# A change to a kernel

A Trainium2 kernel in raw Bass. Each change is traced through the code before it is run; then its result is given, and at the end why.

## The inputs

From the reference program:

~~~python
D_MODEL = 1024
BATCH = 1
SEQ = 512
DEPTH = 1
EPS = 1e-6
POOL_WINDOWS = (2, 4, 8, 16)
POOL_GROUPS = 4
POOL_WIDTH = D_MODEL // 2
POOL_GROUP_DIM = POOL_WIDTH // POOL_GROUPS
DN_HEADS = 8
DN_HEAD_DIM = 128
DN_WIDTH = DN_HEADS * DN_HEAD_DIM
CONV_WIDTH = 4
CHUNK = 64
PEER_HEADS = 8
N_KEYS = 128
N_EXPERTS = N_KEYS * N_KEYS
PEER_TOPK = 16
PEER_HALF = 128
PEER_QUERY_DIM = 2 * PEER_HALF
PEER_BLOCK = 64
SPLIT_POINTS = (
    POOL_WIDTH,
    POOL_WIDTH + 3 * DN_WIDTH,
    POOL_WIDTH + 4 * DN_WIDTH,
    POOL_WIDTH + 4 * DN_WIDTH + DN_HEADS,
    POOL_WIDTH + 4 * DN_WIDTH + 2 * DN_HEADS,
    POOL_WIDTH + 4 * DN_WIDTH + 2 * DN_HEADS + D_MODEL,
)
IN_COLS = POOL_WIDTH + 4 * DN_WIDTH + 2 * DN_HEADS + 2 * D_MODEL
SSD_HEADS = 16
SSD_HEAD_DIM = 64
SSD_INNER = SSD_HEADS * SSD_HEAD_DIM
SSD_GROUPS = 2
SSD_STATE = 128
SSD_CONV = 4
SSD_SCAN_CHUNK = CHUNK
CONV_DIM = SSD_INNER + 2 * SSD_GROUPS * SSD_STATE
SB_HEADS = 16
SB_HEAD_DIM = 64
SB_BLOCK = 128
def setup_inputs(seed=0):
    out = dict(first_inputs(seed))
    for name, value in second_inputs(seed + 1).items():
        if name != "x":
            out[name + "_2"] = value
    return out
def setup_inputs(seed=0):
    import zlib
    import numpy as np
    out = dict(_drawn_inputs(seed))
    spreads = {}
    factors = {'b_gate_2': 8.0, 'conv_b_2': 3.309}
    for name, (base, spread) in spreads.items():
        noise = np.random.default_rng([zlib.crc32(name.encode()), seed]).standard_normal(out[name].shape)
        drawn = base * np.exp(spread * noise) if base else spread * noise
        out[name] = __import__('jax').numpy.asarray(drawn.astype(out[name].dtype))
    for name, factor in factors.items():
        out[name] = (out[name] * factor).astype(out[name].dtype)
    return out
~~~

## The kernel

This version passes the check below. Parts that the changes do not touch are left out, as marked.

~~~python
from contextlib import ExitStack, contextmanager
import numpy as np
import concourse.bass as bass
from concourse import mybir
ALU = mybir.AluOpType
ACT = mybir.ActivationFunctionType
AX = mybir.AxisListType
F32 = mybir.dt.float32
F32R = mybir.dt.float32r
U32 = mybir.dt.uint32
P = 128
D = 1024
S = 512
DC = D // P
TT = S // P
# ... lines 16 to 22 left out
N_KEYS = 128
SSD_HEADS = 16
SB_HEADS = 16
LEVELS = 7
N_PROJ1 = 36
N_MERGE = 32
N_OUT = 8
N_QUERY = 16
# ... lines 31 to 38 stand in the diff
for _name, _n in (("mix_norm", 8), ("ffn_norm", 8), ("pre2", 8), ("pool_scale", 4), ("conv1", 24 * TAPS),
                  ("dn_norm", 1), ("conv2", 12 * TAPS), ("conv2_b", 12), ("ssd_norm", 8), ("gate2_b", 16),
                  ("d_skip", 8)):
    _col(_name, _n)
N_COLS = sum(w for _, w in COLS.values())
PAGE = 2048
SBUF_FROM = 16512
MISC, RAW_AT, SPLIT_AT, X_AT, R = 0, 6, 14, 22, 38
H_AT = R + 57
N_PAGES = R + 65
class Program:
    def __init__(self, nc, io):
        self.nc, self.io = nc, io
        self.base = 0
# ... lines 53 to 55 left out
    def at(self, name, page, shape, dt=F32):
        self.names += 1
        assert page + int(np.prod(shape[1:])) * 4 / PAGE <= N_PAGES, (name, page, shape)
        return self.nc.alloc_sbuf_tensor_at(f"{name}_{self.names}", list(shape), dt,
                                            offset=SBUF_FROM + int(page * PAGE))
    def const(self, name, shape, dt=F32):
        at = self.consts_end
# ... lines 63 to 68 left out
    def sem(self, name):
        self.names += 1
        return self.nc.alloc_semaphore(f"{name}_{self.names}")
    def run(self, stage, *args, **kw):
        before = self.nc.snapshot_sems()
        result = stage(self, *args, **kw)
        self.nc.clear_and_free_semaphores(self.nc.allocated_since(before))
        self.nc.all_engine_barrier()
        return result
    def col(self, name, i=0):
        at = COLS[name][0] + i
        return self.cols[:, at:at + 1]
@contextmanager
def steps(eng, start, end, step):
    with eng.Fori(start // step, end // step) as k:
        yield k * step
def stream_load(g, sp, n):
    base = g.base
    n = min(n, g.total - RAW - base)
    if n <= 0:
        return
    with steps(sp, 0, n, RAW) as i:
        for j in range(RAW):
            sp.wait_ge(g.high_split, i + (base + j + 1))
            sp.wait_ge(g.low_split, i + (base + j + 1))
            sp.dma_start(g.raw[:, j, :], g.io["stream"][i + (base + RAW + j)]).then_inc(g.raw_loaded[j], 16)
def split_high(g, act, i, j, slots=2):
    t = g.base + j
    act.wait_ge(g.raw_loaded[t % RAW], 4 * i + 16 * (t // RAW + 1))
    act.wait_ge(g.tile_used, i + (t + 3 - slots))
    act.activation(g.high[t % slots], g.raw[:, t % RAW, :], ACT.Copy).then_inc(g.high_split, 1)
def split_low(g, dve, i, j, slots=2):
    t = g.base + j
    dve.wait_ge(g.raw_loaded[t % RAW], 4 * i + 16 * (t // RAW + 1))
    dve.wait_ge(g.high_split, i + (t + 1))
    dve.tensor_tensor(g.low[t % slots], g.raw[:, t % RAW, :], g.high[t % slots], ALU.subtract).then_inc(g.low_split, 1)
def tile_done(g, eng, i, j):
    eng.wait_ge(g.tile_used, i + (g.base + j + 3))
def mm_columns(g, pe, t, out, chunks=DC, x=None):
    xh, xl = x or (g.xh, g.xl)
    hi, lo = g.high[t % 2], g.low[t % 2]
# ... lines 110 to 113 left out
        last = pe.matmul(out, lo[:, w], xh[:, c, :], start=False, stop=(c == chunks - 1))
# ... lines 115 to 118 left out
    g.xh = g.at("xh", X_AT, [P, DC, S], F32R)
    g.xl = g.at("xl", X_AT + 8, [P, DC, S], F32R)
    g.raw = g.at("raw", RAW_AT, [P, RAW, TILE])
    hl = g.at("split", SPLIT_AT, [P, 2, 2, TILE], F32R)
    g.high = [hl[:, s, 0, :] for s in range(2)]
    g.low = [hl[:, s, 1, :] for s in range(2)]
# ... lines 125 to 131 left out
    g.last_row = g.const("last_row", [P, P])
# ... lines 133 to 137 left out
    g.low_split = g.sem("low_split")
    g.tile_used = g.sem("tile_used")
# ... lines 140 to 144 left out
        def _(sp):
            sp.dma_start(g.h[:, :, :], io["x"].rearrange("(t p) d -> p t d", p=P)).then_inc(rows_loaded, 16)
            for j in range(RAW):
                sp.dma_start(g.raw[:, j, :], io["stream"][j]).then_inc(g.raw_loaded[j], 16)
            sp.wait_ge(rows_loaded, 16)
        @block.scalar
        def _(act):
            act.dma_start(g.cols[:, :], io["cols"]).then_inc(cols_loaded, 16)
            act.dma_start(g.heads[:, :], io["heads"]).then_inc(heads_loaded, 16)
            act.sem_inc(g.tile_used, 2)
            for j in range(2):
                split_high(g, act, 0, j)
            act.wait_ge(cols_loaded, 16)
            act.wait_ge(heads_loaded, 16)
        @block.vector
        def _(dve):
            for j in range(2):
                split_low(g, dve, 0, j)
# ... lines 163 to 210 left out
        rows = g.at("rows", R + 2, [P, TT, D])
# ... lines 212 to 221 left out
        summed, rooted, scaled, turned, columned, high, low = (
            g.sem(x) for x in ("summed", "rooted", "scaled", "turned", "columned", "x_high", "x_low"))
# ... lines 224 to 227 left out
            def _(sp):
                if first_weight is not None:
                    sp.dma_start(wn[:, :], first_weight).then_inc(norm_loaded, 16)
                if rows_to is not None:
                    sp.wait_ge(scaled, TT)
                    sp.dma_start(rows_to.rearrange("(t p) d -> p t d", p=P), g.h[:, :, :]).then_inc(norm_loaded, 16)
                    sp.wait_ge(norm_loaded, 32)
                if small:
                    sp.dma_start(ws[:, :, 0:m], small[0]).then_inc(small_loaded, 16)
# ... lines 237 to 303 left out
def project(g, act_buf, n_tiles, plain, conv=None, conv_bias=None):
    nc = g.nc
    with ExitStack() as stack:
        out = g.banks(stack, 4, "proj")
        pre = g.at("pre", R + 40, [P, 2, 3 + S])
        mixed = g.at("conv", R + 43, [P, 2, S])
# ... lines 310 to 316 stand in the diff
                stream_load(g, sp, n_tiles)
            @block.tensor
            def _(pe):
                with steps(pe, 0, n_tiles, 4) as i:
                    for j in range(4):
                        pe.wait_ge(g.low_split, i + (base + j + 1))
                        pe.wait_ge(read, i + j)
                        mm_columns(g, pe, base + j, out[j][:, :]).then_inc(g.tile_used, 1)
            @block.scalar
# ... lines 326 to 337 stand in the diff
                    with steps(act, n_plain, n_tiles, 4) as i:
                        for j in range(4):
                            split_high(g, act, i, j + 2)
                            tile_done(g, act, i, j)
                            act.wait_ge(done, i + (j + 1 - n_plain))
                            act.activation(pre[:, j % 2, 3:], out[j][:, :], ACT.Copy).then_inc(read, 1)
                            act.wait_ge(done, i + (j + 3 - n_plain))
# ... lines 345 to 376 left out
XA, Z, Q, K, V = 0, 4, 12, 20, 28
def delta_rows(g, act_buf, rows_ps):
    nc = g.nc
    g.rows = g.at("rows", R + 62, [P, S])
# ... lines 381 to 383 left out
    sq = g.at("sq", R + 56, [P, 2, S])
    neg_a = g.const("neg_a", [P, 1])
    g.sum_c = g.const("sum_c", [P, HEADS, TT])
    g.beta_c = g.const("beta_c", [P, HEADS, TT])
    g.nbeg_c = g.const("nbeg_c", [P, HEADS, TT])
    g.left_c = g.const("left_c", [P, HEADS, TT])
    g.last_c = g.const("last_c", [P, HEADS, TT])
    eg = g.const("eg", [P, HEADS, TT])
    cleared, squared, summed, root, soft, turned, copied, spread, tail = (g.sem(x) for x in (
# ... lines 393 to 476 left out
    def tile(name, page):
        return g.at(name, page, [P, TT, P])
# ... lines 479 to 593 left out
                                pe.matmul(ps(s, 1)[:, c, :], b["st"][:, :], b["qg"][:, c, :], start=True, stop=False)
# ... lines 595 to 631 left out
                        pool.tensor_tensor(b["dec"][:, :, :], b["dec"][:, :, :],
                                           g.upto[:, :].unsqueeze(1).to_broadcast([P, TT, P]),
                                           ALU.mult).then_inc(m["masked"], 1)
# ... lines 635 to 656 left out
                        dve.tensor_scalar(per(b["sel"]), g.rows[:, :], g.head_mask[:, bass.ds(i + s, 1)], None,
                                          ALU.mult).then_inc(m["selected"], 1)
# ... lines 659 to 663 left out
                            ins = dve.tensor_scalar(b["dec"][:, c, :], ps(s, 0)[:, c, :],
                                                    g.sum_c[:, bass.ds(h, 1), c], 0.0, ALU.subtract, ALU.min)
# ... lines 666 to 682 left out
                        dve.tensor_tensor(per(b["attn"]), banks[s][3][:, :], per(b["dec"]),
                                          ALU.mult).then_inc(m["attended"], 1)
# ... lines 685 to 716 left out
                                dve.tensor_copy(b["st"][:, :], ps(s, 0)[:, c, :]).then_inc(m["state_added"], 1)
# ... lines 718 to 726 left out
    sq = g.at("sq", R + 52, [P, 2, S])
# ... lines 728 to 731 left out
    squared, summed, root, spread, normed, gated, high, low = (g.sem(x) for x in (
        "squared", "summed", "root", "spread", "normed", "gated", "y_high", "y_low"))
# ... lines 734 to 795 left out
    count = g.at("count", R + 33, [P, 2, pad])
    head = g.at("head", R + 34, [P, pad])
    loaded, counted, step, mixed, scaled, high, low = (g.sem(x) for x in (
        "pool_w_loaded", "counted", "window_step", "mixed", "pool_scaled", "p_high", "p_low"))
# ... lines 800 to 804 left out
            def _(sp):
                sp.dma_start(w[:, :, :], g.io["pool_w"]).then_inc(loaded, 16)
            @block.gpsimd
            def _(pool):
                pool.iota(count[:, 0, :], pattern=[[1, pad]], base=1, channel_multiplier=0,
                          allow_small_or_imprecise_dtypes=True).then_inc(counted, 1)
# ... lines 811 to 842 left out
            def _(pe):
                pe.wait_ge(loaded, 16)
                for q in range(n_groups):
                    pe.wait_ge(pooled_done, q + 1)
                    pe.matmul(banks[q][:, :], w[:, q, :], pooled[:, q, :], start=True, stop=True).then_inc(mixed, 1)
            @block.scalar
            def _(act):
                for q in range(n_groups):
                    act.wait_ge(scaled, q + 1)
                    act.activation(g.ph[:, q, :], y[:, q, :], ACT.Copy).then_inc(high, 1)
def merge(g, a, a_chunks, b, rows_from, bias=None):
    nc, base = g.nc, g.base
    g.mh = g.at("mh", R + 20, [P, DC, S], F32R)
    g.ml = g.at("ml", R + 28, [P, DC, S], F32R)
    gate = g.at("gate", R + 52, [P, 2, S])
    m = g.at("merged", R + 54, [P, 3, S])
    gated, first, second, both, high, low = (g.sem(x) for x in (
        "gated", "a_gated", "b_gated", "merged", "m_high", "m_low"))
    rows = g.sem("rows_loaded")
# ... lines 862 to 865 left out
            def _(sp):
                sp.dma_start(g.h[:, :, :], rows_from.rearrange("(t p) d -> p t d", p=P)).then_inc(rows, 16)
                stream_load(g, sp, N_MERGE)
                sp.wait_ge(rows, 16)
# ... lines 870 to 919 left out
    nc, base = g.nc, g.base
    banks = g.banks(stack, 2 * TT, "out")
    last = base + N_OUT == g.total
# ... lines 923 to 926 left out
        def _(sp):
            stream_load(g, sp, N_OUT)
# ... lines 929 to 944 left out
        def _(act):
            for c in range(N_OUT - 2 * last):
                split_high(g, act, 0, c + 2)
        @block.vector
        def _(dve):
            for c in range(N_OUT - 2 * last):
                split_low(g, dve, 0, c + 2)
            if not last:
                for q in range(2 * TT):
                    dve.wait_ge(done, q + 1)
                    rows = g.h[:, q // 2, q % 2 * 512:q % 2 * 512 + 512]
                    dve.tensor_tensor(rows, rows, banks[q][:, :], ALU.add).then_inc(added, 1)
    g.base += N_OUT
    return banks
def past(eng, sem, count, passed):
    eng.wait_ge(sem, count)
    eng.sem_inc(passed, 1)
# ... lines 962 to 978 left out
def peer_scores(g):
    nc, base = g.nc, g.base
# ... lines 981 to 993 left out
    with ExitStack() as stack:
        qb = g.banks(stack, 4, "query")
        sb = g.banks(stack, 4, "score")
        with nc.Block() as block:
            @block.sync
            def _(sp):
                sp.dma_start(keys[:, :, :], g.io["keys"]).then_inc(keys_loaded, 16)
                stream_load(g, sp, N_QUERY)
# ... lines 1002 to 1020 left out
            def _(act):
                act.sem_inc(s_read, 3)
                with steps(act, 0, N_QUERY, 4) as i:
                    for j in range(4):
                        split_high(g, act, i, j + 2)
                        tile_done(g, act, i, j)
                        act.wait_ge(scored, i + (j + 1))
                        act.activation(query[:, j % 2, :], qb[j][:, :], ACT.Copy).then_inc(q_read, 1)
            @block.vector
            def _(dve):
                dve.sem_inc(scored, 2)
                with steps(dve, 0, N_QUERY, 4) as i:
                    for j in range(4):
# ... lines 1034 to 1045 left out
                        dve.wait_ge(picked, per_tile * i + per_tile * (j + 1))
                        dve.tensor_copy(g.vals[:, :, bass.ds(i + j, 1), :].rearrange("p t o k -> p t (o k)"),
                                        best[:, s, :, :]).then_inc(kept, 1)
# ... lines 1049 to 1062 stand in the diff
    best = g.at("best", R + 14, [P, HEADS, TOPK])
    where = g.at("where", R + 14.25, [P, HEADS, TOPK], U32)
    part = g.at("part", R + 14.5, [P, 2, hk], U32)
# ... lines 1066 to 1069 left out
    ready, counted, picked, step, grown, turned, kept, hot_made = (g.sem(x) for x in (
# ... lines 1071 to 1076 left out
    with ExitStack() as stack:
        bank = g.banks(stack, 1, "turned")[0]
        down = g.banks(stack, 4, "down")
        activated = g.sem("activated")
        PER = EARLY // TT
# ... lines 1082 to 1087 stand in the diff
                    for j in range(2 * PER):
                        split_low(g, pool, i, j + 2)
            @block.sync
            def _(sp):
                stream_load(g, sp, EARLY)
# ... lines 1093 to 1117 left out
            def _(dve):
                dve.wait_ge(counted, 1)
                with steps(dve, 0, TT, 1) as t:
# ... lines 1121 to 1155 left out
                    dve.tensor_tensor(heads(res[:, 2, :]), heads(res[:, 2, :]),
                                      total[:, 1, :].unsqueeze(2).to_broadcast([P, HEADS, TOPK]),
                                      ALU.mult).then_inc(step, 1)
                    dve.wait_ge(turned, t + 1)
                    for r, out in enumerate((g.first, g.second, g.gate)):
                        dve.tensor_copy(out[:, bass.ds(t * P, P)], bank[:, r * P:r * P + P]).then_inc(kept, 1)
    g.base += EARLY
# ... lines 1163 to 1169 stand in the diff
    hot2 = g.at("hot2", R + 21, [P, 4, QUAD, N_KEYS])
    hot1 = g.at("hot1", R + 25, [P, 4, QUAD, N_KEYS])
# ... lines 1172 to 1178 stand in the diff
        banks = g.banks(stack, 4, "gates")
        with nc.Block() as block:
            @block.gpsimd
            def _(pool):
                pool.sem_inc(product, 4)
                with steps(pool, 0, S // QUAD, 4) as i:
                    pool.wait_ge(second_made, i)
                    pool.tensor_copy(now[:, :], g.second[:, bass.ds(i * QUAD, 4 * QUAD)]).then_inc(now_read, 1)
                    pool.wait_ge(now_read, i // 4 + 1)
                    for j in range(4):
# ... lines 1189 to 1194 left out
                        ins.then_inc(second_made, 1)
            @block.vector
            def _(dve):
                with steps(dve, 0, S // QUAD, 4) as i:
                    for j in range(4):
                        dve.wait_ge(product, i + (j + 1))
                        for k in range(QUAD):
# ... lines 1202 to 1208 stand in the diff
                        ins.then_inc(first_made, 1)
            @block.tensor
            def _(pe):
                with steps(pe, 0, S // QUAD, 4) as i:
# ... lines 1213 to 1218 stand in the diff
                                            start=True, stop=True)
# ... lines 1220 to 1236 stand in the diff
                    for s in range(2):
                        sp.wait_ge(read, i * quads + ((s + 1) * quads + 4))
                        sp.dma_start(g.gates[i + s], stage[s][:, :, :]).then_inc(stored[s], 16)
                for s in range(2):
                    sp.wait_ge(stored[s], 16 * n_groups // 2)
def up_free(n, n_up, n_banks):
    before = n - n_banks if n >= n_banks else max(m for m in range(n_up) if m % n_banks == n) - n_up
    return n_banks + before + 1
def mm_up(g, pe, out, wh, wl, pair, q):
    rows = slice(q // 2 * P, q // 2 * P + P)
    for k in range(2):
        e = 2 * pair + k
        last = mm_rows(g, pe, g.high[e], g.low[e], out, wh[:, e, rows], wl[:, e, rows], q % 2, k == 0, k == 1)
# ... lines 1250 to 1256 left out
def peer_early(g):
    nc, base = g.nc, g.base
    SL, B, UP = 4, 4, 6
    four_slots(g)
    gate = g.at("gate", R, [P, S // GROUP, B, GROUP])
# ... lines 1262 to 1267 left out
    with ExitStack() as stack:
        up = g.banks(stack, UP, "up")
        with nc.Block() as block:
# ... lines 1271 to 1295 left out
            def _(act):
                def high(b, j):
# ... lines 1298 to 1352 left out
def peer_experts(g):
    nc, base = g.nc, g.base
    SL, B, UP = 4, 4, 6
# ... lines 1356 to 1358 left out
    gate = g.at("gate", R, [P, S // GROUP, B, GROUP])
# ... lines 1360 to 1365 left out
    with ExitStack() as stack:
        down = g.banks(stack, 2, "down")
        up = g.banks(stack, UP, "up")
        with nc.Block() as block:
# ... lines 1370 to 1383 left out
            def _(pe):
                with steps(pe, 0, n_blocks, B) as b:
                    i = 2 * b
                    for j in range(B):
                        pe.wait_ge(g.low_split, i + (base + j + 1))
                        pe.wait_ge(activated, b + (j + 1))
                        hi, lo = g.high[j], g.low[j]
# ... lines 1391 to 1425 left out
            def _(dve):
                dve.sem_inc(weighed, 2)
                dve.sem_inc(added, UP)
                with steps(dve, 0, n_blocks, B) as b:
# ... lines 1430 to 1440 left out
                    for pair in range(2):
                        for t in ((6, 7), (8, 9))[pair]:
                            split_low(g, dve, i, t, SL)
                        for q in range(halves):
# ... lines 1445 to 1449 left out
                            rows = g.h[:, q // 2, q % 2 * 512:q % 2 * 512 + 512]
                            dve.tensor_tensor(rows, rows, up[n % UP][:, :], ALU.add).then_inc(added, 1)
# ... lines 1452 to 1472 stand in the diff
        last_ps = g.banks(stack, 1, "last")[0]
        with nc.Block() as block:
            @block.scalar
            def _(act):
                act.activation(neg_a[:, :], g.heads[:, 2:3], ACT.Exp).then_inc(rate, 1)
                act.wait_ge(soft, 2)
                act.activation(t[:, :], v[:, :], ACT.Abs).then_inc(soft, 1)
# ... lines 1480 to 1489 left out
            def _(pe):
                pe.wait_ge(soft, 12)
                for c in range(TT):
                    pe.transpose(cols_ps[:, c * P:c * P + 64], g.rows[:, c * P:c * P + P], g.ident[0:64, 0:64])\
                      .then_inc(turned, 1)
                pe.wait_ge(tail, 2)
                pe.matmul(last_ps[:, 0:TT * nh], g.last_row[:, :], g.sum_c[:, :, :].rearrange("p h c -> p (h c)"),
                          start=True, stop=True).then_inc(spread, 1)
            @block.vector
            def _(dve):
# ... lines 1500 to 1515 left out
                dve.tensor_copy(g.sum_c[:, :, :], cols[:, 0:nh, :]).then_inc(tail, 1)
                dve.tensor_copy(g.dt_c[:, :, :], cols[:, 32:32 + nh, :]).then_inc(tail, 1)
                dve.wait_ge(tail, 3)
                dve.tensor_tensor(g.left_c[:, :, :], last_ps[:, 0:TT * nh].rearrange("p (h c) -> p h c", c=TT),
                                  g.sum_c[:, :, :], ALU.subtract).then_inc(tail, 1)
                dve.wait_ge(tail, 5)
# ... lines 1522 to 1547 stand in the diff
        xb, sb, yb = g.banks(stack, 3, "ssd")
# ... lines 1549 to 1554 stand in the diff
                    if q:
                        pe.wait_ge(m["scores_read"], q)
                        pe.wait_ge(m["b_read"], q)
# ... lines 1558 to 1564 left out
                def spread(n):
                    pe.wait_ge(m["selected"], 2 * n + 2)
                    pe.wait_ge(m["diffed"], 2 * n)
                    for s in range(2):
                        pe.matmul(wide[s][:, :], g.ones[0:SSD_HEADS, :], sel[s][:, :], start=True,
                                  stop=True).then_inc(m["spread"], 1)
                def turn(n):
                    pe.wait_ge(m["x_copied"], n + 1)
                    pe.wait_ge(m["x_scaled"], 2 * n)
                    for c in range(TT):
                        last = pe.transpose(chunks(xb)[:, c, :], x[:, c, :], g.ident[:, :])
                    last.then_inc(m["x_turned"], 1)
                def states(n, q):
                    pe.wait_ge(m["x_scaled"], 2 * n + 2)
                    for c in range(TT - 1):
                        last = pe.matmul(chunks(sb)[:, c, :], b_rows[q][:, c, :], xleft[:, c, :], start=True,
                                         stop=True)
                    last.then_inc(m["states_made"], 1)
                def output(n):
# ... lines 1584 to 1587 left out
                    for s in range(2):
                        half = slice(64 * s, 64 * s + 64)
                        for c in range(TT):
                            last = pe.matmul(chunks(yb)[half, c, :], xdt[:, c, half], attn[s][:, c, :],
                                             start=True, stop=(c == 0))
                            if c:
# ... lines 1594 to 1622 stand in the diff
                    act.wait_ge(m["spread"], 2 * n + 2)
                    for s in range(2):
                        act.activation(flat(grown[s]), wide[s][:, :], ACT.Exp).then_inc(m["exp_made"], 1)
# ... lines 1626 to 1639 stand in the diff
                    for s in range(2):
                        dve.tensor_scalar(sel[s][:, :], g.rows[0:SSD_HEADS, :],
                                          g.head_mask[0:SSD_HEADS, bass.ds(2 * n + s, 1)], None,
                                          ALU.mult).then_inc(m["selected"], 1)
                def decays(n, first=False):
# ... lines 1645 to 1653 left out
                def prepare(n, q, last=False):
# ... lines 1655 to 1670 left out
                    dve.tensor_copy(st[:, 0, :], chunks(sb)[:, 0, :]).then_inc(m["states_added"], 1)
# ... lines 1672 to 1683 left out
                def finish_y(n):
                    dve.wait_ge(m["y_made"], n + 1)
                    dve.scalar_tensor_tensor(out=y[:, :], in0=act_buf[:, bass.ds(n + SX, 1), :]
                                             .rearrange("p o s -> p (o s)"),
                                             scalar=g.cols[:, bass.ds(n + COLS["d_skip"][0], 1)], in1=yb[:, :],
                                             op0=ALU.mult, op1=ALU.add).then_inc(m["y_read"], 1)
# ... lines 1690 to 1721 stand in the diff
    with ExitStack() as stack:
        banks = g.banks(stack, SSD_GROUPS, "mean")
        with nc.Block() as block:
# ... lines 1725 to 1736 left out
            def _(pe):
                for n in range(DC):
                    pe.wait_ge(squared, n + 1)
                    pe.matmul(banks[n // per][:, :], g.ones[:, :], sq[:, n % 2, :], start=(n % per == 0),
                              stop=(n % per == per - 1)).then_inc(summed, 1)
            @block.vector
            def _(dve):
# ... lines 1744 to 1752 left out
                for n in range(DC + 1):
# ... lines 1754 to 1759 left out
                    if n:
                        dve.wait_ge(high, n)
                        dve.tensor_tensor(g.yl[:, n - 1, :], y[:, (n - 1) % 2, :], g.yh[:, n - 1, :],
                                          ALU.subtract).then_inc(low, 1)
def stick_breaking(g, act_buf):
    nc = g.nc
    OFF = (0, 512, 1024, 896)
# ... lines 1767 to 1774 stand in the diff
    m = {n: g.sem(n) for n in ("qk_copied", "v_copied", "v_turned", "v_read", "logits", "abs_made", "exp_made",
                               "log_made", "softened", "soft_masked", "summed", "weights", "masked", "out_made",
                               "out_gated", "o_high", "pool_passed")}
    with ExitStack() as stack:
        lg = [stack.enter_context(nc.psum_tensor(f"logits{s}", [P, 3 * 512], F32)) for s in range(2)]
        vb, ob = g.banks(stack, 2, "attn")
        pairs = SB_HEADS // 2
# ... lines 1782 to 1784 left out
        with nc.Block() as block:
            @block.tensor
            def _(pe):
                def logits(s):
                    half = slice(64 * s, 64 * s + 64)
                    for kb in (0, 1, 3, 2):
                        last = pe.matmul(kb_of(lg[s], kb), ks[half, kb * P:kb * P + P],
                                         qs[half, kb * P:], start=(kb != 3), stop=True,
                                         skip_group_check=True)
# ... lines 1794 to 1807 left out
                def output(n, s):
# ... lines 1809 to 1890 left out
                    dve.tensor_copy(vr[:, :, :].rearrange("p c n -> p (c n)"), vb[:, :]).then_inc(m["v_read"], 1)
# ... lines 1892 to 1916 left out
def finish(g, banks):
# ... lines 1918 to 1922 left out
    st = g.at("stats", R + 11.5, [P, 4, TT])
# ... lines 1924 to 1927 left out
        def _(sp):
            sp.dma_start(wp[:, :], g.io["norm_post"]).then_inc(loaded, 16)
            for t in range(TT):
                sp.wait_ge(added, 2 * t + 2)
                sp.dma_start(g.io["out"][t * P:t * P + P, :], res[:, t, :]).then_inc(stored, 16)
            sp.wait_ge(stored, 16 * TT)
            for j in range(RAW):
                sp.wait_ge(g.raw_loaded[j], 16 * (g.total // RAW))
        @block.scalar
        def _(act):
            for q in range(2 * TT):
                act.activation(junk[:, :], banks[q][:, :], ACT.Square, accum_out=ss[:, q // 2, q % 2:q % 2 + 1])\
                   .then_inc(summed, 1)
                act.wait_ge(summed, q + 1)
            act.wait_ge(root, 3)
            act.activation(st[:, 2, :], st[:, 1, :], ACT.Sqrt).then_inc(root, 1)
# ... lines 1944 to 1963 left out
def build(nc, io, until=99):
    g = Program(nc, io)
    setup(g)
    with ExitStack() as block1:
# ... lines 1968 to 1974 stand in the diff
        g.run(delta_norm, act1)
    if until > 3:
        g.run(pool_mix, act1)
        g.run(merge, (g.ph, g.pl), len(POOL_WINDOWS), (g.yh, g.yl), io["x"])
# ... lines 1979 to 1986 left out
    if until > 6:
        g.run(peer_early)
        g.run(peer_experts)
    if until > 7:
        rows2 = nc.dram_tensor("rows2", [S, D], F32, kind="Internal").ap()
        with ExitStack() as stack:
# ... lines 1993 to 2005 stand in the diff
        with ExitStack() as stack:
            g.run(finish, g.run(mix_out, stack))
    if until < 99:
        with nc.Block() as block:
            @block.sync
            def _(sp):
                for j in range(RAW):
                    sp.wait_ge(g.raw_loaded[j], 16 * (g.base // RAW + 1))
    return g
def _tiles(w):
    k, n = w.shape
    t = w.reshape(k // P, P, n // P, P).transpose(2, 1, 0, 3).reshape(n // P, P, k)
    return np.pad(t, ((0, 0), (0, 0), (0, TILE - k)))
def _columns(v):
    return np.asarray(v).reshape(-1, P).T
def layout(a):
    a = {k: np.asarray(v) for k, v in a.items()}
    w1, w2 = a["w_in"][0], a["w_in_2"][0]
    t1, lg = 512 + 4096, 512 + 4096 + 16
    stream = [_tiles(w1[:, 0:512]), _tiles(w1[:, 512 + 3072:t1]), _tiles(w1[:, 512:512 + 3072])]
# ... lines 2026 to 2028 left out
    stream.append(_tiles(a["peer_w_query"][0]))
    down = _tiles(a["peer_down"][0].T)
    up = a["peer_up"][0].reshape(N_KEYS, P, D)
    stream += [down[:EARLY], up[:EARLY]]
# ... lines 2033 to 2039 stand in the diff
    stream.append(a["w_out_2"][0].reshape(DC, P, D))
    stream = np.concatenate(stream)
    assert len(stream) == N_TILES
# ... lines 2043 to 2074 left out
~~~

## The check

Each version is built for the chip and then run in the instruction-level simulator with its race detector on. The run must end, and the outputs must be finite and agree with the reference within bounds. A version can fail by a data race, a semaphore race, a deadlock, NaN or inf, wrong values, a read of memory that it has not written, or a refusal by the build. The simulator fills memory that was never written with NaN and refuses most reads of bytes that still belong to an earlier tile.

## Change 1, to the kernel above

~~~diff
--- before.py
+++ after.py
@@ -31,8 +31,9 @@
 EARLY = 24
 N_PEER = 2 * N_KEYS
 N_PROJ2A = 20
-N_PROJ2B = 32
-N_TILES = N_PROJ1 + N_MERGE + N_OUT + N_QUERY + N_PEER + N_PROJ2A + N_PROJ2B + N_MERGE + N_OUT
+N_SSD = 8
+N_PROJ2B = 24
+N_TILES = N_PROJ1 + N_MERGE + N_OUT + N_QUERY + N_PEER + N_PROJ2A + N_SSD + N_PROJ2B + N_MERGE + N_OUT
 COLS = {}
 def _col(name, n):
     COLS[name] = (sum(w for _, w in COLS.values()), n)
@@ -310,7 +311,7 @@
         read, summed, done = (g.sem(x) for x in ("bank_read", "conv_step", "conv_out"))
         cleared, silu = g.sem("pad_cleared"), g.sem("silu_done")
         base = g.base
-        n_plain = sum(n for n, _, _ in plain)
+        n_plain = sum(p[0] for p in plain)
         with nc.Block() as block:
             @block.sync
             def _(sp):
@@ -326,12 +327,13 @@
             def _(act):
                 act.sem_inc(read, 3)
                 at = 0
-                for n, func, scale in plain:
+                for n, place, func, scale in plain:
                     with steps(act, at, at + n, 4) as i:
                         for j in range(4):
                             split_high(g, act, i, j + 2)
                             tile_done(g, act, i, j)
-                            act.activation(act_buf[:, i + j, :], out[j][:, :], func, scale=scale).then_inc(read, 1)
+                            act.activation(act_buf[:, i + (j + place - at), :], out[j][:, :], func, scale=scale)\
+                               .then_inc(read, 1)
                     at += n
                 if n_tiles > n_plain:
                     act.wait_ge(cleared, 1)
@@ -1049,14 +1051,16 @@
                         dve.tensor_copy(g.keyno[:, :, bass.ds(i + j, 1), :].rearrange("p t o k -> p t (o k)"),
                                         where[:, s, :, :]).then_inc(kept, 1)
     g.base += N_QUERY
+QUAD = 4
+AHEAD = 4 * QUAD
 def peer_pick(g):
     nc, base = g.nc, g.base
     g.early = g.at("early", R + 29, [P, EARLY, S])
     hk = HEADS * TOPK
     g.first = g.at("first", R + 17, [P, S])
-    g.second = g.at("second", R + 18, [P, S])
-    g.gate = g.at("gate", R + 19, [P, S])
-    g.count = g.at("count", R + 20, [P, N_KEYS])
+    g.gate = g.at("gate", R + 18, [P, S])
+    g.second = g.at("second", R + 19, [P, S + AHEAD])
+    g.count = g.at("count", R + 20.25, [P, N_KEYS])
     cand = g.at("cand", R + 21, [P, HEADS, TOPK, TOPK])
     work = g.at("work", R + 25, [P, HEADS, TOPK, TOPK])
     hot = g.at("hot", R, [P, 2, HEADS, TOPK, TOPK])
@@ -1082,6 +1086,7 @@
         with nc.Block() as block:
             @block.gpsimd
             def _(pool):
+                pool.memset(g.second[:, S:], 0.0)
                 pool.iota(g.count[:, :], pattern=[[1, N_KEYS]], base=0, channel_multiplier=0,
                           allow_small_or_imprecise_dtypes=True).then_inc(counted, 1)
                 with steps(pool, 0, EARLY, 2 * PER) as i:
@@ -1163,7 +1168,6 @@
 GROUP = 32
 def peer_gates(g):
     nc = g.nc
-    QUAD = 4
     BY_POOL = 2
     n_groups = S // GROUP
     g.gates = nc.dram_tensor("gates", [n_groups, P, N_KEYS, GROUP], F32, kind="Internal").ap()
@@ -1172,7 +1176,8 @@
     now = g.at("now", R + 16.5, [P, 4 * QUAD])
     now_read, passed = g.sem("now_read"), g.sem("passed")
     stage = [g.at(f"stage{s}", R + 8 * s, [P, N_KEYS, GROUP]) for s in range(2)]
-    second_made, first_made, product, read = (g.sem(x) for x in ("second_hot", "first_hot", "product", "read"))
+    second_made, first_made, third_made, product, read, apart, act_passed = (g.sem(x) for x in (
+        "second_hot", "first_hot", "second_hot_by_act", "product", "read", "apart", "act_passed"))
     stored = [g.sem(f"stored{s}") for s in range(2)]
     quads = GROUP // QUAD
     with ExitStack() as stack:
@@ -1202,7 +1207,7 @@
                             t = i * QUAD + (j * QUAD + k)
                             ins = dve.tensor_scalar(hot1[:, j, k, :], g.count[:, :], g.first[:, bass.ds(t, 1)],
                                                     g.gate[:, bass.ds(t, 1)], ALU.is_equal, ALU.mult)
-                        for k in range(BY_POOL, QUAD):
+                        for k in range(BY_POOL, QUAD - 1):
                             t = i * QUAD + (j * QUAD + k)
                             ins = dve.tensor_scalar(hot2[:, j, k, :], g.count[:, :], g.second[:, bass.ds(t, 1)],
                                                     None, ALU.is_equal)
@@ -1213,6 +1218,7 @@
                     for j in range(4):
                         pe.wait_ge(second_made, i + (j + 1))
                         pe.wait_ge(first_made, i + (j + 1))
+                        pe.wait_ge(third_made, i + (j + 1))
                         pe.wait_ge(read, i + (j + 1))
                         for k in range(QUAD):
                             ins = pe.matmul(banks[j][:, k * P:k * P + P], hot2[:, j, k, :], hot1[:, j, k, :],
@@ -1220,17 +1226,30 @@
                         ins.then_inc(product, 1)
             @block.scalar
             def _(act):
+                def distance(n, j):
+                    t = n * QUAD + (j * QUAD + QUAD - 1)
+                    act.activation(hot2[:, j % 4, QUAD - 1, :], g.count[:, :], ACT.Abs, scale=-1.0,
+                                   bias=g.second[:, bass.ds(t, 1)]).then_inc(apart, 1)
+                def last_row(n, j):
+                    act.wait_ge(apart, n + (j + 1))
+                    hot = hot2[:, j % 4, QUAD - 1, :]
+                    act.activation(hot, hot, ACT.Relu, scale=-1.0, bias=1.0).then_inc(third_made, 1)
                 act.sem_inc(read, 4)
+                for j in range(4):
+                    distance(0, j)
+                    last_row(0, j)
                 with steps(act, 0, n_groups, 2) as i:
                     for s in range(2):
                         act.wait_ge(stored[s], 8 * i)
                         with steps(act, 0, quads, 4) as q:
+                            n = i * quads + q
                             for j in range(4):
-                                n = i * quads + q
-                                act.wait_ge(product, n + (s * quads + j + 5))
+                                past(act, product, n + (s * quads + j + 5), act_passed)
+                                distance(n, s * quads + j + 4)
                                 act.activation(
                                     stage[s][:, :, bass.ds(q * QUAD + j * QUAD, QUAD)],
                                     banks[j][:, :].rearrange("p (t e) -> p e t", e=N_KEYS), ACT.Copy).then_inc(read, 1)
+                                last_row(n, s * quads + j + 4)
             @block.sync
             def _(sp):
                 with steps(sp, 0, n_groups, 2) as i:
@@ -1452,21 +1471,21 @@
     two_slots(g)
     g.base += 2 * n_blocks
 SZ, SX, SB_, SC = 0, 8, 16, 18
-AQ, AK, AV, AZ = 0, 8, 16, 24
+AQ, AK, AV, AZ = 0, 8, 20, 28
 SSD_GROUPS = 2
 def ssd_rows(g, rows_ps):
     nc = g.nc
     nh = SSD_HEADS
-    g.rows = g.at("ssd_rows", R + 20, [64, S])
-    v = g.at("v", R + 21, [nh, S])
-    t = g.at("t", R + 22, [nh, S])
-    dt = g.at("dt", R + 23, [nh, S])
-    da = g.at("da", R + 24, [nh, S])
-    neg_a = g.at("neg_a", R + 25, [nh, 1])
-    g.sum_c = g.at("ssd_sum", R + 25.25, [P, nh, TT])
-    g.dt_c = g.at("ssd_dt", R + 25.5, [P, nh, TT])
-    g.left_c = g.at("ssd_left", R + 25.75, [P, nh, TT])
-    g.last_c = g.at("ssd_last", R + 26, [P, nh, TT])
+    g.rows = g.at("ssd_rows", R + 52, [64, S])
+    v = g.at("v", R + 53, [nh, S])
+    t = g.at("t", R + 54, [nh, S])
+    dt = g.at("dt", R + 55, [nh, S])
+    da = g.at("da", R + 56, [nh, S])
+    neg_a = g.at("neg_a", R + 57, [nh, 1])
+    g.sum_c = g.at("ssd_sum", R + 57.25, [P, nh, TT])
+    g.dt_c = g.at("ssd_dt", R + 57.5, [P, nh, TT])
+    g.left_c = g.at("ssd_left", R + 57.75, [P, nh, TT])
+    g.last_c = g.at("ssd_last", R + 58, [P, nh, TT])
     soft, turned, tail, spread, rate = (g.sem(x) for x in ("softplus", "turned", "scalars", "last_spread", "rate"))
     with ExitStack() as stack:
         cols_ps = g.banks(stack, 1, "cols")[0]
@@ -1522,26 +1541,29 @@
                 dve.tensor_tensor(g.left_c[:, :, :], g.left_c[:, :, :], g.dt_c[:, :, :], ALU.mult).then_inc(tail, 1)
                 dve.wait_ge(tail, 6)
 def ssd(g, act_buf):
-    nc = g.nc
+    nc, base = g.nc, g.base
+    v_out = g.at("v_out", R + AV, [P, N_SSD, S])
     def tile(name, page):
         return g.at(name, R + page, [P, TT, P])
     def flat(b):
         return b[:, :, :].rearrange("p c n -> p (c n)")
-    sel = [g.at(f"sel{s}", R + 27 + s, [SSD_HEADS, S]) for s in range(2)]
-    grown = [tile(f"grown{s}", 29 + s) for s in range(2)]
-    dec = [tile(f"dec{s}", 31 + s) for s in range(2)]
-    attn = [tile(f"attn{s}", 33 + s) for s in range(2)]
-    cg = [tile(f"cg{s}", 35 + s) for s in range(2)]
-    x = tile("x", 37)
-    xdt, xleft = tile("xdt", 38), tile("xleft", 39)
-    st = g.at("st", R + 40, [P, TT - 1, P])
-    y = g.at("y", R + 41, [P, S])
-    scores = [tile(f"scores{q}", 42 + q) for q in range(SSD_GROUPS)]
-    b_rows = [tile(f"b_rows{q}", 44 + q) for q in range(SSD_GROUPS)]
+    sel = [g.at(f"sel{s}", R + 28 + s, [SSD_HEADS, S]) for s in range(2)]
+    grown = [tile(f"grown{s}", 30 + s) for s in range(2)]
+    dec = [tile(f"dec{s}", 32 + s) for s in range(2)]
+    attn = [tile(f"attn{s}", 34 + s) for s in range(2)]
+    cg = [tile(f"cg{s}", 36 + s) for s in range(2)]
+    x = tile("x", 38)
+    xdt, xleft = tile("xdt", 39), tile("xleft", 40)
+    st = g.at("st", R + 41, [P, TT - 1, P])
+    y = g.at("y", R + 42, [P, S])
+    scores = [tile(f"scores{q}", 43 + q) for q in range(SSD_GROUPS)]
+    b_rows = [tile(f"b_rows{q}", 45 + q) for q in range(SSD_GROUPS)]
     m = {n: g.sem(n) for n in ("prepared", "scores_read", "b_read", "selected", "spread", "exp_made", "x_copied",
                                "diffed", "decayed", "masked", "attended", "c_scaled", "x_turned", "x_scaled",
-                               "states_made", "states_added", "y_made", "y_read")}
+                               "states_made", "states_added", "y_made", "y_read", "v_read")}
     pairs = SSD_HEADS // 2 // SSD_GROUPS
+    n_pairs = SSD_GROUPS * pairs
+    BEFORE = 5
     with ExitStack() as stack:
         wide = g.banks(stack, 2, "wide")
         prep = g.banks(stack, 2, "prep")
@@ -1549,6 +1571,9 @@
         def chunks(b):
             return b[:, :].rearrange("p (c n) -> p c n", n=P)
         with nc.Block() as block:
+            @block.sync
+            def _(sp):
+                stream_load(g, sp, N_SSD)
             @block.tensor
             def _(pe):
                 for q in range(SSD_GROUPS):
@@ -1594,29 +1619,44 @@
                                 last = pe.matmul(chunks(yb)[half, c, :], st[:, c - 1, half], cg[s][:, c, :],
                                                  start=False, stop=True)
                     last.then_inc(m["y_made"], 1)
-                def step(n, q):
-                    spread(n + 1)
-                    turn(n + 1)
-                    output(n)
-                    states(n + 1, q)
+                def v_tile(n, start, stop):
+                    t = base + n
+                    if start == 0:
+                        pe.wait_ge(g.low_split, t + 1)
+                        if n < 2:
+                            pe.wait_ge(m["scores_read"], SSD_GROUPS)
+                            pe.wait_ge(m["b_read"], SSD_GROUPS)
+                        else:
+                            pe.wait_ge(m["v_read"], n - 1)
+                    out, hi, lo = prep[n % 2][:, :], g.high[t % 2], g.low[t % 2]
+                    for c in range(start, stop):
+                        w = slice(c * P, c * P + P)
+                        pe.matmul(out, hi[:, w], g.xh[:, c, :], start=(c == 0), stop=False, skip_group_check=True)
+                        pe.matmul(out, hi[:, w], g.xl[:, c, :], start=False, stop=False, skip_group_check=True)
+                        last = pe.matmul(out, lo[:, w], g.xh[:, c, :], start=False, stop=(c == DC - 1),
+                                         skip_group_check=True)
+                    if stop == DC:
+                        last.then_inc(g.tile_used, 1)
                 spread(0)
                 turn(0)
-                pe.wait_ge(m["b_read"], 1)
+                v_tile(0, 0, BEFORE)
                 states(0, 0)
-                for q in range(SSD_GROUPS):
-                    if q:
-                        pe.wait_ge(m["b_read"], q + 1)
-                        step(q * pairs - 1, q)
-                    with steps(pe, q * pairs, q * pairs + pairs - 1, 1) as n:
-                        step(n, q)
-                output(SSD_GROUPS * pairs - 1)
+                v_tile(0, BEFORE, DC)
+                for n in range(1, n_pairs):
+                    spread(n)
+                    turn(n)
+                    v_tile(n, 0, BEFORE)
+                    output(n - 1)
+                    v_tile(n, BEFORE, DC)
+                    states(n, n // pairs)
+                output(n_pairs - 1)
             @block.scalar
             def _(act):
                 for q in range(SSD_GROUPS):
                     act.wait_ge(m["prepared"], q + 1)
                     act.activation(flat(scores[q]), prep[0][:, :], ACT.Copy).then_inc(m["scores_read"], 1)
                     act.activation(flat(b_rows[q]), prep[1][:, :], ACT.Copy).then_inc(m["b_read"], 1)
-                with steps(act, 0, pairs * SSD_GROUPS, 1) as n:
+                for n in range(n_pairs):
                     act.wait_ge(m["x_turned"], n)
                     act.activation(flat(x), act_buf[:, n + SX, :], ACT.Copy).then_inc(m["x_copied"], 1)
                     act.wait_ge(m["c_scaled"], 2 * n)
@@ -1626,14 +1666,17 @@
                     for s in range(2):
                         act.wait_ge(m["diffed"], 2 * n + (s + 1))
                         act.activation(flat(dec[s]), flat(dec[s]), ACT.Exp).then_inc(m["decayed"], 1)
+                    split_high(g, act, 0, n + 2)
+                    act.activation(v_out[:, n, :], prep[n % 2][:, :], ACT.Copy).then_inc(m["v_read"], 1)
             @block.gpsimd
             def _(pool):
-                with steps(pool, 0, pairs * SSD_GROUPS, 1) as n:
+                for n in range(n_pairs):
                     for s in range(2):
                         pool.wait_ge(m["decayed"], 2 * n + (s + 1))
                         pool.tensor_tensor(dec[s][:, :, :], dec[s][:, :, :],
                                            g.upto[:, :].unsqueeze(1).to_broadcast([P, TT, P]),
                                            ALU.mult).then_inc(m["masked"], 1)
+                    split_low(g, pool, 0, n + 2)
             @block.vector
             def _(dve):
                 def select(n):
@@ -1690,32 +1733,26 @@
                     dve.wait_ge(m["y_read"], n + 1)
                     z = act_buf[:, bass.ds(n + SZ, 1), :].rearrange("p o s -> p (o s)")
                     dve.tensor_tensor(z, y[:, :], z, ALU.mult)
-                def step(n, q, last=False):
-                    decays(n + 1)
-                    finish_y(n)
-                    prepare(n + 1, q, last)
-                n_pairs = SSD_GROUPS * pairs
                 select(0)
                 decays(0, first=True)
                 dve.wait_ge(m["scores_read"], 1)
                 prepare(0, 0)
-                for q in range(SSD_GROUPS):
-                    if q:
-                        dve.wait_ge(m["scores_read"], q + 1)
-                        step(q * pairs - 1, q)
-                    with steps(dve, q * pairs, q * pairs + pairs - 1 - q // (SSD_GROUPS - 1), 1) as n:
-                        step(n, q)
-                step(n_pairs - 2, SSD_GROUPS - 1, last=True)
+                for n in range(1, n_pairs):
+                    decays(n)
+                    finish_y(n - 1)
+                    dve.wait_ge(m["scores_read"], n // pairs + 1)
+                    prepare(n, n // pairs, last=(n == n_pairs - 1))
                 finish_y(n_pairs - 1)
+    g.base += N_SSD
 def ssd_norm(g, act_buf):
     nc = g.nc
     g.yh = g.at("yh", R + 36, [P, DC, S], F32R)
     g.yl = g.at("yl", R + 44, [P, DC, S], F32R)
-    sq = g.at("sq", R + 20, [P, 2, S])
-    v = g.at("v", R + 22, [P, SSD_GROUPS, S])
-    t = g.at("t", R + 24, [P, SSD_GROUPS, S])
-    r = g.at("r", R + 26, [P, SSD_GROUPS, S])
-    y = g.at("y", R + 28, [P, 2, S])
+    sq = g.at("sq", R + 52, [P, 2, S])
+    v = g.at("v", R + 54, [P, SSD_GROUPS, S])
+    t = g.at("t", R + 56, [P, SSD_GROUPS, S])
+    r = g.at("r", R + 58, [P, SSD_GROUPS, S])
+    y = g.at("y", R + 60, [P, 2, S])
     squared, summed, root, scaled, high, low = (g.sem(x) for x in (
         "squared", "summed", "root", "scaled", "y_high", "y_low"))
     per = DC // SSD_GROUPS
@@ -1767,8 +1804,8 @@
     WIDE = 1280
     g.oh = g.at("oh", R + AQ, [P, DC, S], F32R)
     g.ol = g.at("ol", R + AK, [P, DC, S], F32R)
-    ks, qs, vs = (g.at(n, R + 32 + k, [P, S]) for k, n in enumerate(("ks", "qs", "vs")))
-    vr = g.at("v_rows", R + 35, [P, TT, P])
+    ks, qs, vs = (g.at(n, R + 16 + k, [P, S]) for k, n in enumerate(("ks", "qs", "vs")))
+    vr = g.at("v_rows", R + 19, [P, TT, P])
     tmp = g.at("tmp", R + 52, [P, WIDE])
     soft = [g.at(f"soft{s}", R + 54.5 + 2.5 * s, [P, WIDE]) for s in range(2)]
     weight = [g.at(f"weight{s}", R + 59.5 + 2.5 * s, [P, WIDE]) for s in range(2)]
@@ -1968,7 +2005,7 @@
         act1 = g.act1 = g.at("act1", R, [P, N_PROJ1, S])
         rows1 = g.banks(block1, 1, "rows1")[0]
         g.run(normed_columns, "mix_norm", small=(io["w_ba"], rows1[0:64, :]))
-        g.run(project, act1, N_PROJ1, ((4, ACT.Copy, 1.0), (8, ACT.Silu, 1.0)), "conv1")
+        g.run(project, act1, N_PROJ1, ((4, XA, ACT.Copy, 1.0), (8, Z, ACT.Silu, 1.0)), "conv1")
         g.run(delta_rows, act1, rows1)
     if until > 2:
         g.run(delta_rule, act1)
@@ -1993,13 +2030,14 @@
             dt_ps = g.banks(stack, 1, "dt")[0]
             g.run(normed_columns, "pre2", (io["w_dt"], dt_ps[0:SSD_HEADS, :]), io["final_norm"], rows2)
             act2 = g.at("act2a", R, [P, N_PROJ2A, S])
-            g.run(project, act2, N_PROJ2A, ((8, ACT.Silu, 1.0),), "conv2", "conv2_b")
+            g.run(project, act2, N_PROJ2A, ((8, SZ, ACT.Silu, 1.0),), "conv2", "conv2_b")
             g.run(ssd_rows, dt_ps)
         g.run(ssd, act2)
         g.run(ssd_norm, act2)
     if until > 8:
-        act2 = g.at("act2b", R, [P, N_PROJ2B, S])
-        g.run(project, act2, N_PROJ2B, ((8, ACT.Copy, 64 ** -0.5), (16, ACT.Copy, 1.0), (8, ACT.Silu, 1.0)))
+        act2 = g.at("act2b", R, [P, AZ + DC, S])
+        g.run(project, act2, N_PROJ2B, ((8, AQ, ACT.Copy, 64 ** -0.5), (8, AK, ACT.Copy, 1.0),
+                                         (8, AZ, ACT.Silu, 1.0)))
         g.run(stick_breaking, act2)
     if until > 9:
         g.run(merge, (g.yh, g.yl), DC, (g.oh, g.ol), rows2, "gate2_b")
@@ -2033,7 +2071,8 @@
     stream.append(np.stack([down[EARLY:].reshape(-1, 4, P, TILE), up[EARLY:].reshape(-1, 4, P, TILE)], 1)
                   .reshape(-1, P, TILE))
     z, xbc, dt, q = 1024, 2560, 2576, 2576 + 1024
-    stream += [_tiles(w2[:, 0:z]), _tiles(w2[:, z:xbc]), _tiles(w2[:, dt:dt + 4096])]
+    stream += [_tiles(w2[:, 0:z]), _tiles(w2[:, z:xbc]), _tiles(w2[:, dt + 2048:dt + 3072]),
+               _tiles(w2[:, dt:dt + 2048]), _tiles(w2[:, dt + 3072:dt + 4096])]
     g0 = dt + 4096
     stream.append(np.stack([_tiles(w2[:, g0:g0 + D]), _tiles(a["w_ssd_proj_2"][0]), _tiles(w2[:, g0 + D:]),
                             _tiles(a["w_sb_proj_2"][0])], 1).reshape(-1, P, TILE))
~~~

### Trace

1. The hunks, in order.
- Constants: N_PROJ2B 32→24 plus N_SSD = 8, so N_TILES keeps its sum.
- `project`: `plain` entries gain `place`, and the output index becomes `i + (j + place - at)`.
- `peer_pick`: gate moves to R+18, second to R+19 with 16 extra columns, count to R+20.25; a Pool memset covers the tail.
- `peer_gates`: ACT makes row k=3 of `hot2`; new semaphores `third_made`, `apart`, `act_passed`; DVE makes k=2 only; PE waits on `third_made`.
- AV 16→20 and AZ 24→28; the `ssd_rows` buffers move to R+52..58.
- `ssd`: unrolled; streams 8 V tiles through `prep`, `high/low`, `v_read` and `v_out`; tiles shift by one page.
- `ssd_norm` scratch moves to R+52..62; the stick-breaking scratch to R+16..20.
- `build` and `layout`: new call tuples, act2b is [P,36,S], and the stream is reordered.

2. `project`. First call: XA=0 at 0 and Z=4 at 4, so nothing moves. act2a: place 0. act2b: Q to 0..7, K to 8..15, then at=16 and place=28, so the first index is 16+0+12=28 and the last 20+3+12=35. The buffer has 36 pages, ending at R+36, where `yh` begins. Closed.

3. Stream order. Columns from `dt`: q 0–1023, k 1024–2047, v 2048–3071, z 3072–4095. The new list is z, xbc, v(8), q+k(16), z(8). The consumers take 20, 8 and 24 tiles. It agrees.

4. `peer_pick` space. second is 528·4 = 2112 B, 1.03 pages from R+19, ending at 20.03. count runs 20.25–20.5 and cand starts at 21. gate is 18–19. Lines 1066–1069, which may place small tiles, are left out. The printed neighbours do not collide. The memset of columns 512..527 has no increment, but its readers are in `peer_gates`, after `all_engine_barrier`; DVE writes only columns 0..511.

5. `peer_gates` indices. The prologue makes quads 0–3, t = 3, 7, 11, 15. In the loop, i=0, s=0, q=0, j=0 makes quad 4 in slot 0. Last trip: i=14, q=4, s=1, j=3 gives n=116, quad 131, t = 527. The memset column exists and is finite. Nobody multiplies that quad.

6. Can ACT overwrite `hot2` while PE reads it? `product` starts with 4 from Pool. Before writing quad 4, ACT passes product ≥ 0+0+0+5, so PE's quad 0 is complete. In the middle, quad n+8+j+4 for s=1 waits n+8+j+5, again the product of the quad four earlier. PE's new use waits `third_made >= i + (j+1)`: the prologue yields 4 and each loop step one more, in order. Closed by the `past` line.

7. ACT read-after-write between `distance` and `last_row`. `act.wait_ge(apart, n + (j + 1))`: quad 4 is the fifth distance, and the wait is 5. It is on the same semaphore, incremented by ACT alone. The in-place Relu computes 1−|second−count|, clipped: exact one-hot for integers. ACT's operands are SBUF with a [P,1] bias, which the Trainium skill's ScalarE page allows.

8. Cycle in the gates? PE for quad 4 needs `read` 5 and `third_made` 5. ACT produces both after product 5, which is PE's quad 0. ACT's wait on `stored` depends on SP storing earlier groups, which depends on earlier `read`. No cycle. DVE still binds `ins` at k=2, and its `first_made` increment follows both loops as before.

9. Moved `ssd_rows`. R+57..58 lies over g.h (H_AT = R+57, 8 pages). Is h still live? `normed_columns` stores h to `rows2` and SP waits `norm_loaded` 32, and merge reloads h from `rows2`. So h is dead there. The rows and scalars live R+52..58.125 through ssd, whose tiles end at R+47. project's pre/conv (R+40..45) finish earlier.

10. ssd space. `v_out` is R+20..28; act2a ends at R+20; sel starts at 28; b_rows ends at 47. xh/xl lie below R. `ssd_norm` writes yh/yl at R+36..52 and scratch at 52..62, after ssd. Then act2b takes R..36, Q/K/Z skipping 20..28, so V survives under the act2b view of the same bytes. Stick-breaking scratch at R+16..20 overlaps none of Q, K, V, Z.

11. V tile counting. base = 36+32+8+16+256+20 = 368, a multiple of 4. At entry tiles 368 and 369 are split. ACT trip n=0: t=370, waits tile_used ≥ 371. `tile_used` is 2 + tiles finished, so 371 means tile 368 is complete. ACT then overwrites high[0] and copies prep[0] into `v_out`. Middle n=4: t=374, wait 375, tile 372 complete. Last n=7: t=377, wait 378, tile 375 complete; two tiles stand ready for the next base 376. `split_low` on Pool waits the raw load and high_split t+1, which carries the release of the low slot too. The loader waits on both split counters.

12. PSUM `prep`. n=0 and 1 wait scores_read and b_read 2, so the scores banks are evacuated. n=2 waits v_read 1, the read of prep[0]; n=7 waits v_read 6, tile 5's bank prep[1]. ACT reads prep[n%2] while PE may write other banks. The Trainium skill's PSUM page warns that engines meeting in one bank × quadrant raise a collision; here the waits separate them. Interleaved output and states matmuls use yb and sb, so the open V group's has_written bits are untouched. The removed `b_read` waits are replaced by v_tile's stronger one before states(0).

13. Does the split wait deadlock? ACT trip n ends only when v_tile(n) is complete. For n=1, PE does spread(1), turn(1), V first part, output(0), V rest. output(0) needs DVE's work on pair 0, fed by ACT trip 0's exps and Pool's mask. turn(1) needs ACT trip 1's x copy, which follows trip 0's split, which needs v_tile(0), earlier on PE. v_tile(2) needs low tile 370 from Pool trip 0. n=7 has the same pattern: v_tile(7) needs tile 375, Pool trip 5. states(n) after V needs x_scaled from prepare(n), which uses finish_y(n−1) from output(n−1). Forward everywhere.

14. DVE unrolling. The old order prepared 1..7 with `last` only at 7; the new loop does the same, and scores_read is awaited as n//4+1. The bodies left out are called with the same arguments.

15. Weighing. No fault followed from the printed lines. The riskiest new access is ACT's read of `prep[n % 2]` with no wait of its own; it is closed by split_high's tile_used wait, which counts that very V tile. Residual risk lies in tiles placed in omitted lines. The forecast is a pass.

Verdict before the run: it passes the check (chance of passing: 86 in 100).

### Result

The version read memory that it had not written, or went out of bounds.

~~~text
RuntimeError: Attempt to read data for sbuf tensor act2b_407_8840 (id: 190) accessed memory that's potentially conflicting with
  - v_out_351_7635 (line 60, 
~~~

## Trying a fix

The message names act2b_407 (id 190) as the tensor read and v_out_351 as the one that conflicts; it is cut after "line 60,". In `ssd`, ACT writes V through `v_out = g.at("v_out", R + AV, ...)`, pages R+20 to R+28. `build` then makes a second tensor at R with 36 pages. The new `project` call writes its pages 0 to 15 and 28 to 35 only, so pages 20 to 27 still belong to `v_out`. The read is likely the V copy in `stick_breaking`, in a left-out line indexed by AV. Step 10 took shared bytes for a shared tensor. The new `v_out` line set this off. V must be written and read through one tensor. The reader is left out, so the writer has to use act2b, made in `ssd` and reused by `build`.

~~~diff
--- before.py
+++ after.py
@@ -1543,5 +1543,5 @@
 def ssd(g, act_buf):
     nc, base = g.nc, g.base
-    v_out = g.at("v_out", R + AV, [P, N_SSD, S])
+    g.act2b = g.at("act2b", R, [P, AZ + DC, S])
     def tile(name, page):
         return g.at(name, R + page, [P, TT, P])
@@ -1668,5 +1668,5 @@
                         act.activation(flat(dec[s]), flat(dec[s]), ACT.Exp).then_inc(m["decayed"], 1)
                     split_high(g, act, 0, n + 2)
-                    act.activation(v_out[:, n, :], prep[n % 2][:, :], ACT.Copy).then_inc(m["v_read"], 1)
+                    act.activation(g.act2b[:, AV + n, :], prep[n % 2][:, :], ACT.Copy).then_inc(m["v_read"], 1)
             @block.gpsimd
             def _(pool):
@@ -2036,5 +2036,5 @@
         g.run(ssd_norm, act2)
     if until > 8:
-        act2 = g.at("act2b", R, [P, AZ + DC, S])
+        act2 = g.act2b
         g.run(project, act2, N_PROJ2B, ((8, AQ, ACT.Copy, 64 ** -0.5), (8, AK, ACT.Copy, 1.0),
                                          (8, AZ, ACT.Silu, 1.0)))
~~~

V goes to pages AV to AV+7 of the tensor that `stick_breaking` receives, so its bytes belong to act2b. Addresses and waits stay the same. The new risk is that act2b spans act2a and the `ssd` scratch while those are live, but only pages 20 to 27 are written then. The passing kernel already wrote `oh` inside act2b beside live pages, which suggests tracking by bytes. A fault later in `stick_breaking` or `merge` may still be hidden. A pass is likely. Chance of passing: 89 in 100.

The patched version passed the check.

The run confirms that the refused read met bytes owned by `v_out`, and that writing V through `g.act2b` satisfies the check; the patched version was not run on a chip. The same values reach the same bytes under the same waits, so the patch only quiets the check and gives up no overlap. The V read in `stick_breaking` is inferred, since its lines are left out. Making the tensor in `build` and passing it to `ssd` would also serve.

## Why change 1 failed

The rule is the check's own: it "refuses most reads of bytes that still belong to an earlier tile". Before the change, one `project` call wrote all 32 pages through the tensor that `stick_breaking` reads. By the code a chip would find V: same addresses and dtype, `all_engine_barrier` between stages, and no printed write to R+20..28 in between. Only the checker objects.

The trace in hindsight. Step 10 went wrong: "so V survives under the act2b view of the same bytes". It checked addresses and assumed that a second `alloc_sbuf_tensor_at` tensor may read bytes written through another. The section on the check states the opposite, and both names stood in printed lines, as did the three `project` tuples that leave the V pages unwritten. Step 15 then named the `prep[n % 2]` read as the riskiest access and passed over this one.

Step 12 says that the groups using yb and sb leave V's bits untouched; that holds, since those are other banks. Recounted, the page indices of step 2 and the base of 368 in step 11 hold as well.

To carry over. When a change writes part of a buffer in an earlier stage under a second tensor name at the same address, check that each later read uses the name that wrote those bytes, because this simulator records which tensor owns the bytes, and a matching address is not enough.
